# A change to a kernel

A Trainium2 kernel in Tile for eight cores. Each change is traced through the code before it is run; then its result is given, and at the end why.

## The inputs

From the reference program:

~~~python
D_MODEL = 1024
BATCH = 1
SEQ = 1024
DEPTH = 2
N_MIXERS = 2
N_CONV_LAYERS = (DEPTH + 1) // 2
N_GDN_LAYERS = DEPTH // 2
D_FF = 4 * D_MODEL
CONV_WIDTH = 31
GDN_HEADS = 8
GDN_HEAD_K = D_MODEL // GDN_HEADS
GDN_HEAD_V = D_MODEL // GDN_HEADS
GDN_KEY_DIM = GDN_HEADS * GDN_HEAD_K
GDN_VAL_DIM = GDN_HEADS * GDN_HEAD_V
GDN_QKV_DIM = 2 * GDN_KEY_DIM + GDN_VAL_DIM
GDN_IN_DIM = GDN_QKV_DIM + GDN_VAL_DIM + 2 * GDN_HEADS
SHORT_CONV_WIDTH = 4
CHUNK = 64
NORM_EPS = 1e-6
kernel_name = 'hybrid_conformer_conv_gated_deltanet_trunk'
~~~

The reference program's inputs, by name, type and shape, before any split over the cores:

~~~text
x: bfloat16 [1, 1024, 1024]
norm_mix_g: bfloat16 [2, 1024]
norm_ffn_g: bfloat16 [2, 1024]
final_norm_g: bfloat16 [1024]
cv_w_pw1: bfloat16 [1, 1024, 2048]
cv_b_pw1: bfloat16 [1, 2048]
cv_w_dw: bfloat16 [1, 31, 1024]
cv_b_dw: bfloat16 [1, 1024]
cv_ln_g: bfloat16 [1, 1024]
cv_ln_b: bfloat16 [1, 1024]
cv_w_pw2: bfloat16 [1, 1024, 1024]
cv_b_pw2: bfloat16 [1, 1024]
gdn_w_in: bfloat16 [1, 1024, 4112]
gdn_conv_w: bfloat16 [1, 4, 3072]
gdn_a_log: bfloat16 [1, 8]
gdn_dt_bias: bfloat16 [1, 8]
gdn_norm_g: bfloat16 [1, 128]
gdn_w_out: bfloat16 [1, 1024, 1024]
mlp_w1: bfloat16 [2, 1024, 4096]
mlp_w2: bfloat16 [2, 4096, 1024]
~~~

## The kernel

This version passes the check below.

~~~python
from concourse import mybir
import concourse.bass as bass
bf = mybir.dt.bfloat16
f32 = mybir.dt.float32
ACT = mybir.ActivationFunctionType
OP = mybir.AluOpType
G8 = [list(range(8))]
AC = ("core_a", "core_b", "hbm")
EPS = 1e-6
def input_shard_spec():
    return {
        "cv_w_dw": (None, None, AC),
        "cv_b_dw": (None, AC),
        "mlp_w1": (None, None, AC),
        "mlp_w2": (None, AC, None),
    }
def kernel(tc, ins, outs):
    nc = tc.nc
    out = outs[0]
    V, S, T, P = nc.vector, nc.scalar, nc.tensor, nc.gpsimd
    with tc.sbuf_pool(name="sb", bufs=1) as sb, tc.sbuf_pool(name="wk", bufs=2) as wk, \
            tc.psum_pool(name="ps", bufs=8) as pp, tc.manual_schedule(engines={mybir.EngineType.PE}):
        def bank(dt=f32, n=512):
            return pp.tile([128, n], dt, tag="b", name="bank")
        pid = nc.sync.partition_id()
        xt = sb.tile([128, 1024], bf, name="xt")
        for h in range(2):
            nc.sync.dma_start(out=xt[64 * h:64 * h + 64, :], in_=ins["x"][0][bass.ds(pid * 64 + h * 512, 64), :])
        wp1 = wk.tile([128, 8, 2, 128], bf, name="wp1", tag="zt")
        for j in range(2):
            nc.sync.dma_start(out=wp1[:, :, j, :], in_=ins["cv_w_pw1"][0][:, bass.ds(pid * 128 + j * 1024, 128)].rearrange("(k p) n -> p k n", p=128))
        NV = 103
        vr = sb.tile([NV, 128], bf, name="vr")
        def rows(q, r, n, ap):
            q.dma_start(out=vr[r:r + n, :], in_=ap)
        rows(S, 0, 16, ins["norm_mix_g"].rearrange("l (k p) -> (l k) p", p=128))
        rows(S, 71, 31, ins["cv_w_dw"][0])
        rows(S, 56, 1, ins["cv_b_dw"][:, :])
        for j in range(2):
            rows(nc.sync, 57 + j, 1, ins["cv_b_pw1"][:, bass.ds(pid * 128 + 1024 * j, 128)])
        rows(S, 16, 16, ins["norm_ffn_g"].rearrange("l (k p) -> (l k) p", p=128))
        rows(S, 32, 8, ins["cv_ln_g"][0].rearrange("(k p) -> k p", p=128))
        rows(S, 40, 8, ins["cv_ln_b"][0].rearrange("(k p) -> k p", p=128))
        rows(S, 48, 8, ins["cv_b_pw2"][0].rearrange("(k p) -> k p", p=128))
        for j in range(3):
            rows(nc.sync, 59 + 4 * j, 4, ins["gdn_conv_w"][0][:, bass.ds(pid * 128 + j * 1024, 128)])
        rows(S, 102, 1, ins["gdn_norm_g"][:, :])
        hp = sb.tile([128, 2], bf, name="hp")
        nc.sync.dma_start(out=hp[:, 0:1], in_=ins["gdn_dt_bias"][0][bass.ds(pid, 1)].partition_broadcast(128))
        nc.sync.dma_start(out=hp[:, 1:2], in_=ins["gdn_a_log"][0][bass.ds(pid, 1)].partition_broadcast(128))
        fg = sb.tile([128, 1024], bf, name="fg")
        nc.sync.dma_start(out=fg[:], in_=ins["final_norm_g"][:].partition_broadcast(128))
        idb = sb.tile([128, 128], bf, name="idb")
        idf = sb.tile([128, 128], f32, name="idf")
        for t in (idb, idf):
            P.memset(t[:], 0.0)
            P.affine_select(out=t[:], in_=t[:], pattern=[[-1, 128]], compare_op=OP.not_equal, fill=1.0, base=0, channel_multiplier=1)
        on1k = sb.tile([128, 128], bf, name="on1k")
        P.memset(on1k[:], 1.0 / 1024)
        on128 = sb.tile([128, 128], bf, name="on128")
        P.memset(on128[:], 1.0 / 128)
        ones = sb.tile([128, 128], bf, name="ones")
        P.memset(ones[:], 1.0)
        epst = sb.tile([128, 1], f32, name="epst")
        P.memset(epst[:], EPS)
        vc = sb.tile([128, NV], f32, name="vc")
        def bc(ap, shape):
            return ap.to_broadcast(shape)
        def fold(w, r, eng=V, after=None):
            for k in range(8):
                i = eng.tensor_scalar(out=w[:, k], in0=w[:, k], scalar1=vc[:, r + k:r + k + 1], scalar2=None, op0=OP.mult)
                if after is not None:
                    sched_after(i, after)
        last = [None]
        def SA(**kw):
            last[0] = S.activation(**kw)
            return last[0]
        def norm(hT, h, onesm, name):
            sq = wk.tile([128, 512], bf, name="nsq")
            SA(out=sq[:], in_=hT[:, h], func=ACT.Square)
            ps = bank()
            for k in range(8):
                T.matmul(ps[:, 0:64], lhsT=onesm[:], rhs=sq[:, k * 64:(k + 1) * 64], start=k == 0, stop=k == 7)
            sd = wk.tile([128, 64], f32, name="nsd")
            SA(out=sd[:], in_=ps[:, 0:64], func=ACT.Ln, bias=epst[:])
            rs = wk.tile([128, 64], f32, name="nrs")
            SA(out=rs[:], in_=sd[:], func=ACT.Exp, scale=-0.5)
            hn = wk.tile([128, 512], bf, name="nhn")
            V.tensor_tensor(out=hn[:].rearrange("p (k t) -> p k t", k=8), in0=hT[:, h].rearrange("p (k t) -> p k t", k=8),
                            in1=bc(rs[:].unsqueeze(1), [128, 8, 64]), op=OP.mult)
            return hn
        def allgather(src, h):
            dst = wk.tile([128, 8, 8, 64], bf, name=f"ag{h}", bufs=1)
            d = dst[:].rearrange("p r k t -> p r (k t)")
            with tc.collective(replica_groups=G8, shared_outs=[d], sems=1) as cc:
                inc = cc.remote_dma_broadcast_einops(d, src[:], remote_sem=cc.sems[0], repeat="R p f -> S p R f")
                cc.wait_inc(cc.sems[0], inc, acquire=[d])
            return dst
        def alltoall(src, dst):
            with tc.collective(replica_groups=G8, shared_outs=[dst], sems=1) as cc:
                inc = cc.remote_dma_broadcast_einops(dst, src, remote_sem=cc.sems[0], rearrange="R p S f -> S p R f")
                cc.wait_inc(cc.sems[0], inc, acquire=[dst])
        def new_h():
            return sb.tile([128, 2, 512], f32, name="hT", tag="hT", bufs=2)
        def sched_after(i, j):
            tc.add_manual_dep(i.ins, j.ins.name if hasattr(j, "ins") else j.name, mybir.DependencyInfo(mybir.DependencyClass.NoSync, mybir.DependencyReason.DATA), reason="order")
        gate = []
        def gated(d):
            tc.add_manual_dep(d.ins, gate[0].ins.name, mybir.DependencyInfo(mybir.DependencyClass.Sync, mybir.DependencyReason.DATA), reason="load after")
        def drain(*gens):
            for g in gens:
                for _ in g:
                    pass
        def weave(main, *fillers):
            fs = list(fillers)
            for n in main:
                for _ in range(n or 0):
                    while fs:
                        try:
                            next(fs[0])
                            break
                        except StopIteration:
                            fs.pop(0)
            return fs
        def preload(func=None):
            i = S.preload_act_table(func) if func else S.preload_act_table_set("natural_log_exp_and_others")
            if last[0] is not None:
                sched_after(i, last[0])
            last[0] = i
        preload()
        def warm(n):
            ps = bank()
            for _ in range(n):
                T.matmul(ps[:], lhsT=idb[:], rhs=xt[:, 0:512], start=True, stop=True)
        px = bank(bf, 1024)
        for k in range(8):
            T.transpose(px[:, k * 128:(k + 1) * 128], xt[:, k * 128:(k + 1) * 128], idb[:])
        h0 = new_h()
        for h, f in enumerate((V.tensor_copy, S.copy)):
            f(h0[:, h].rearrange("p (k t) -> p k t", k=8), px[:].rearrange("p (k h t) -> p h k t", k=8, h=2)[:, h])
        ub = sb.tile([128, 32 + 1024], bf, name="ub")
        V.memset(ub[:, 0:32], 0.0)
        ags = [allgather(norm(h0, h, on1k, "a"), h) for h in range(2)]
        pv = bank(bf, 1024)
        T.transpose(pv[:, 0:NV], vr[:], idb[0:NV, 0:NV])
        V.tensor_copy(vc[:], pv[:, 0:NV])
        fold(wp1, 0)
        dg = wk.tile([128, 31, 128], bf, name="dg", tag="rv", bufs=1)
        for k in range(31):
            V.tensor_scalar(out=dg[:, k, :], in0=idb[:], scalar1=vc[:, 71 + k:72 + k], scalar2=None, op0=OP.mult)
        preload(ACT.Sigmoid)
        warm(10)
        for h in range(2):
            ag = ags[h]
            pa, pg = bank(), bank()
            for j, ps in ((1, pg), (0, pa)):
                for k in range(8):
                    T.matmul(ps[:], lhsT=wp1[:, k, j, :], rhs=ag[:, :, k, :], start=k == 0, stop=k == 7)
            sg = wk.tile([128, 512], bf, name="sg", tag="rl")
            sgi = SA(out=sg[:], in_=pg[:], func=ACT.Sigmoid, bias=vc[:, 58:59])
            if h == 0:
                gate[:] = [sgi]
            V.scalar_tensor_tensor(out=ub[:, 32 + 512 * h:544 + 512 * h], in0=pa[:], scalar=vc[:, 57:58], in1=sg[:], op0=OP.add, op1=OP.mult)
        preload()
        wp2 = sb.tile([128, 8, 1024], bf, name="wp2", tag="wsq")
        gated(nc.sync.dma_start(out=wp2[:], in_=ins["cv_w_pw2"][0].rearrange("(k p) n -> p k n", p=128)))
        w1 = [sb.tile([128, 8, 512], bf, name="w1_0", tag="w1"), None]
        w2 = [sb.tile([128, 4, 1024], bf, name="w2_0", tag="w2"), None]
        def load_w1(l):
            gated(nc.sync.dma_start(out=w1[l][:], in_=ins["mlp_w1"][l].rearrange("(k p) n -> p k n", p=128)))
        def load_w2(l):
            gated(nc.sync.dma_start(out=w2[l][:], in_=ins["mlp_w2"][l].rearrange("(k p) n -> p k n", p=128)))
        h0b = new_h()
        V.tensor_tensor(out=h0b[:].rearrange("p h (k t) -> p h k t", k=8), in0=h0[:].rearrange("p h (k t) -> p h k t", k=8),
                        in1=bc(vc[:, 48:56].unsqueeze(1).unsqueeze(3), [128, 2, 8, 64]), op=OP.add)
        crs = [None, None]
        def conv(h):
            ps = bank()
            for k in range(31):
                T.matmul(ps[:], lhsT=dg[:, k, :], rhs=ub[:, 2 + k + 512 * h:514 + k + 512 * h], start=k == 0, stop=k == 30)
                if k % 4 == 3:
                    yield
            cs = wk.tile([128, 8, 64], bf, name="cs")
            SA(out=cs[:], in_=ps[:].rearrange("p (s t) -> p s t", s=8), func=ACT.Identity, bias=vc[:, 56:57])
            crs[h] = wk.tile([128, 8, 64], bf, name="cr")
            alltoall(cs[:], crs[h][:])
        tri = sb.tile([128, 128], f32, name="tri")
        onesf = sb.tile([128, 128], f32, name="onesf")
        mneg = sb.tile([128, 2, 128], bf, name="mneg")
        bd = sb.tile([128, 8, 128], bf, name="bd")
        nm = sb.tile([128, 7, 128], bf, name="nm")
        nm1T = sb.tile([128, 128], bf, name="nm1T")
        gd = sb.tile([128, 12, 128], bf, name="gd")
        Yall = sb.tile([128, 6, 4, 128], bf, name="Yall")
        dtb = sb.tile([128, 1], f32, name="dtb")
        lgb = sb.tile([128, 2, 8, 64], bf, name="lgb")
        nea = sb.tile([128, 1], f32, name="nea")
        def consts():
            gated(P.tensor_copy(lgb[:], bc(vc[:, 32:48].rearrange("p (w k) -> p w k", w=2).unsqueeze(3), [128, 2, 8, 64])))
            gated(P.memset(tri[:], 1.0))
            P.affine_select(out=tri[:], in_=tri[:], pattern=[[1, 128]], compare_op=OP.is_ge, fill=0.0, base=0, channel_multiplier=-1)
            gated(P.memset(onesf[:], 1.0))
            gated(P.memset(mneg[:], 0.0))
            for w in range(2):
                P.affine_select(out=mneg[:, w, :], in_=mneg[:, w, :], pattern=[[1, 128]], compare_op=OP.is_ge, fill=-1e30, base=w - 1, channel_multiplier=-1)
            gated(P.memset(bd[:], 1.0))
            for l in range(7):
                b = 1 << l
                v = bd[:, l, :].rearrange("p (c b) -> p c b", b=b)
                P.affine_select(out=v, in_=v, pattern=[[-b, 128 // b], [0, b]], compare_op=OP.is_ge, fill=0.0, base=0, channel_multiplier=1)
                P.affine_select(out=v, in_=v, pattern=[[b, 128 // b], [0, b]], compare_op=OP.is_ge, fill=0.0, base=b - 1, channel_multiplier=-1)
            V.tensor_tensor(out=nm[:], in0=bd[:, 0:7, :], in1=bd[:, 1:8, :], op=OP.subtract)
            P.affine_select(out=nm[:], in_=nm[:], pattern=[[0, 7], [-1, 128]], compare_op=OP.is_ge, fill=0.0, base=0, channel_multiplier=1)
            V.tensor_tensor(out=nm1T[:], in0=bd[:, 0, :], in1=bd[:, 1, :], op=OP.subtract)
            P.affine_select(out=nm1T[:], in_=nm1T[:], pattern=[[1, 128]], compare_op=OP.is_ge, fill=0.0, base=0, channel_multiplier=-1)
            for k in range(12):
                V.tensor_scalar(out=gd[:, k, :], in0=idb[:], scalar1=vc[:, 59 + k:60 + k], scalar2=None, op0=OP.mult)
            V.memset(Yall[:], 0.0)
            gated(V.tensor_copy(dtb[:], hp[:, 0:1]))
            gated(SA(out=nea[:], in_=hp[:, 1:2], func=ACT.Exp))
            V.tensor_scalar(out=nea[:], in0=nea[:], scalar1=-1.0, scalar2=None, op0=OP.mult)
        consts()
        drain(conv(0))
        sls = [None, None]
        wg = sb.tile([128, 8, 4, 128], bf, name="wg")
        wab = sb.tile([128, 8, 16], bf, name="wab")
        def ln_silu(h):
            cr = crs[h]
            pm = bank()
            for s in range(8):
                T.matmul(pm[:, 0:64], lhsT=on1k[:], rhs=cr[:, s, :], start=s == 0, stop=s == 7)
            xc = wk.tile([128, 8, 64], bf, name="xc")
            gate[:] = [V.tensor_tensor(out=xc[:], in0=cr[:], in1=bc(pm[:, 0:64].unsqueeze(1), [128, 8, 64]), op=OP.subtract)]
            sq = wk.tile([128, 8, 64], bf, name="lsq", tag="nsq")
            SA(out=sq[:], in_=xc[:], func=ACT.Square)
            yield 2
            pv2 = bank()
            for s in range(8):
                T.matmul(pv2[:, 0:64], lhsT=on1k[:], rhs=sq[:, s, :], start=s == 0, stop=s == 7)
            sd = wk.tile([128, 64], f32, name="lsd")
            SA(out=sd[:], in_=pv2[:, 0:64], func=ACT.Ln, bias=epst[:])
            rs = wk.tile([128, 64], f32, name="lrs")
            SA(out=rs[:], in_=sd[:], func=ACT.Exp, scale=-0.5)
            V.tensor_tensor(out=xc[:], in0=xc[:], in1=bc(rs[:].unsqueeze(1), [128, 8, 64]), op=OP.mult)
            preload(ACT.Silu)
            V.tensor_tensor(out=xc[:], in0=xc[:], in1=lgb[:, 0], op=OP.mult)
            V.tensor_tensor(out=xc[:], in0=xc[:], in1=lgb[:, 1], op=OP.add)
            sls[h] = wk.tile([128, 8, 64], bf, name="sl")
            SA(out=sls[h][:], in_=xc[:], func=ACT.Silu)
            preload()
            yield 9
        h1 = new_h()
        mags = [None, None]
        def square_mm(w, src, hin, hout, h):
            po = bank()
            for m in range(8):
                for s in range(8):
                    T.matmul(po[:, m * 64:(m + 1) * 64], lhsT=w[:, s, m * 128:(m + 1) * 128], rhs=src[:, s, :], start=s == 0, stop=s == 7)
                if m % 2:
                    yield
            V.tensor_tensor(out=hout[:, h], in0=po[:], in1=hin[:, h], op=OP.add)
            mags[h] = allgather(norm(hout, h, on1k, "m"), h)
            yield 3
        zts, sds, rvs = {}, {}, {}
        def up(l, h, ag):
            zts[h] = wk.tile([128, 4, 512], bf, name="zt")
            for m in range(4):
                ps = bank()
                for k in range(8):
                    T.matmul(ps[:], lhsT=w1[l][:, k, m * 128:(m + 1) * 128], rhs=ag[:, :, k, :], start=k == 0, stop=k == 7)
                    if k == 3:
                        yield
                r = wk.tile([128, 512], bf, name="rl")
                gate[:] = [SA(out=r[:], in_=ps[:], func=ACT.Relu)]
                V.tensor_tensor(out=zts[h][:, m, :], in0=r[:], in1=r[:], op=OP.mult)
                yield
        def down(l, h):
            sds[h] = wk.tile([128, 8, 8, 64], bf, name="sd", bufs=1)
            for m in range(8):
                ps = bank()
                for k in range(4):
                    T.matmul(ps[:], lhsT=w2[l][:, k, m * 128:(m + 1) * 128], rhs=zts[h][:, k, :], start=k == 0, stop=k == 3)
                (V.tensor_copy if m % 2 else S.copy)(sds[h][:, :, m, :], ps[:].rearrange("p (s t) -> p s t", s=8))
                yield
            rvs[h] = wk.tile([128, 8, 512], bf, name="rv", bufs=1)
            alltoall(sds[h][:].rearrange("p s m t -> p s (m t)"), rvs[h][:])
        def fold_in(hin, hout, h, after):
            ps = bank()
            for r in range(8):
                T.matmul(ps[:], lhsT=idb[:], rhs=rvs[h][:, r, :], start=r == 0, stop=r == 7)
            V.tensor_tensor(out=hout[:, h], in0=ps[:], in1=hin[:, h], op=OP.add)
            after(hout, h)
        def steps(g, n):
            for _ in range(n):
                next(g)
        cB = conv(1)
        for _ in range(4):
            next(cB)
        rest = weave(ln_silu(0), cB)
        load_w1(0)
        drain(*rest)
        drain(square_mm(wp2, sls[0], h0b, h1, 0))
        fold(w1[0], 16)
        drain(ln_silu(1))
        load_w2(0)
        uA = up(0, 0, mags[0])
        steps(uA, 3)
        drain(square_mm(wp2, sls[1], h0b, h1, 1))
        drain(uA)
        gags = [None, None]
        def after_mlp0(h2, h):
            gags[h] = allgather(norm(h2, h, on1k, "g"), h)
        for j in range(4):
            gated(nc.sync.dma_start(out=wg[:, :, j, :], in_=ins["gdn_w_in"][0][:, bass.ds(pid * 128 + j * 1024, 128)].rearrange("(k p) n -> p k n", p=128)))
        gated(nc.sync.dma_start(out=wab[:], in_=ins["gdn_w_in"][0][:, 4096:4112].rearrange("(k p) n -> p k n", p=128)))
        drain(down(0, 0))
        h2 = new_h()
        uB = up(0, 1, mags[1])
        steps(uB, 6)
        fold_in(h1, h2, 0, after_mlp0)
        drain(uB)
        fold(wg, 8)
        wa = sb.tile([128, 8, 2], bf, name="wa")
        vpid = V.partition_id()
        for w in range(2):
            V.tensor_tensor(out=wa[:, :, w:w + 1], in0=wab[:, :, bass.ds(vpid + 8 * w, 1)], in1=vc[:, 8:16].unsqueeze(2), op=OP.mult)
        drain(down(0, 1))
        pb = sb.tile([128, 3, 4 + 1024], bf, name="pb", tag="t6")
        V.memset(pb[:, :, 0:4], 0.0)
        wo = sb.tile([128, 8, 1024], bf, name="wo", tag="wsq")
        St = sb.tile([128, 8, 128], bf, name="St")
        def b1(ap, n=4):
            return bc(ap.unsqueeze(1), [128, n, 128])
        class Gdn:
            def __init__(s, c):
                s.c = c
                s.kq = None
            def tile(s, shape, dt, name, **kw):
                return wk.tile(shape, dt, name=name, **kw)
            def proj(s, js):
                ag = gags[s.c]
                for j in js:
                    ps = bank()
                    for k in range(8):
                        T.matmul(ps[:], lhsT=wg[:, k, j, :], rhs=ag[:, :, k, :], start=k == 0, stop=k == 7)
                        if k == 3:
                            yield
                    if j < 3:
                        V.tensor_copy(pb[:, j, 4 + 512 * s.c:516 + 512 * s.c], ps[:])
                    else:
                        s.zs = s.tile([128, 512], bf, "zs")
                        s.last = SA(out=s.zs[:], in_=ps[:], func=ACT.Silu)
                    yield
            def gates(s):
                ag = gags[s.c]
                pa = bank()
                for i in range(4):
                    for k in range(8):
                        for j in range(2):
                            T.matmul(pa[64 * j:64 * j + 64, 2 * i:2 * i + 2], lhsT=ag[:, 2 * i + j, k, :], rhs=wa[:, k, :], start=k == 0, stop=k == 7)
                    if i % 2:
                        yield
                pav = pa[:, 0:8].rearrange("p (i w) -> p w i", w=2)
                ga = s.tile([128, 2, 4], f32, "ga")
                V.tensor_scalar(out=ga[:, 0, :], in0=pav[:, 0, :], scalar1=dtb[:], scalar2=None, op0=OP.add)
                V.tensor_scalar(out=ga[:, 1, :], in0=pav[:, 1, :], scalar1=-1.0, scalar2=None, op0=OP.mult)
                gn = s.tile([128, 2, 4], f32, "gn")
                V.scalar_tensor_tensor(out=gn[:], in0=ga[:], scalar=-1.0, in1=ga[:], op0=OP.mult, op1=OP.min)
                SA(out=gn[:], in_=gn[:], func=ACT.Exp)
                SA(out=gn[:], in_=gn[:], func=ACT.Ln, bias=1.0)
                V.scalar_tensor_tensor(out=gn[:], in0=ga[:], scalar=0.0, in1=gn[:], op0=OP.max, op1=OP.add)
                gg = s.tile([128, 4], f32, "gg")
                V.tensor_scalar(out=gg[:], in0=gn[:, 0, :], scalar1=nea[:], scalar2=None, op0=OP.mult)
                s.lb = s.tile([128, 4], f32, "lb")
                V.tensor_scalar(out=s.lb[:], in0=gn[:, 1, :], scalar1=-1.0, scalar2=None, op0=OP.mult)
                yield
                pG = bank()
                T.matmul(pG[:, 0:4], lhsT=tri[:], rhs=gg[:], start=True, stop=True)
                T.matmul(pG[:, 4:8], lhsT=onesf[:], rhs=gg[:], start=True, stop=True, skip_group_check=True)
                s.G = s.tile([128, 2, 4], f32, "G")
                V.tensor_copy(s.G[:], pG[:, 0:8].rearrange("p (w i) -> p w i", w=2))
                yield
            def conv(s, js):
                c = s.c
                if s.kq is None:
                    s.kq = s.tile([128, 4, 2, 128], bf, "kq")
                    s.vt = s.tile([128, 4, 128], bf, "vt")
                for j in js:
                    dst = (s.kq[:, :, 1, :], s.kq[:, :, 0, :], s.vt[:])[j]
                    ps = bank()
                    for k in range(4):
                        T.matmul(ps[:], lhsT=gd[:, 4 * j + k, :], rhs=pb[:, j, 1 + k + 512 * c:1 + k + 512 * c + 512], start=k == 0, stop=k == 3)
                    s.last = SA(out=dst, in_=ps[:].rearrange("p (n t) -> p n t", n=4), func=ACT.Silu)
                    yield
            def prep(s):
                kq = s.kq
                s.sk = s.tile([128, 4, 2, 128], bf, "sk", bufs=1)
                V.tensor_tensor(out=s.sk[:], in0=kq[:], in1=kq[:], op=OP.mult)
                s.pkk = bank()
                for n in range(4):
                    T.matmul(s.pkk[:, 128 * n:128 * n + 128], lhsT=kq[:, n, 0, :], rhs=kq[:, n, 0, :], start=True, stop=True)
                yield 1
                pc = bank()
                for n in range(4):
                    for w in range(2):
                        T.matmul(pc[:, 2 * n + w:2 * n + w + 1], lhsT=s.sk[:, n, w, :], rhs=ones[:, 0:1], start=True, stop=True)
                lr = s.tile([128, 4, 2], f32, "lr")
                SA(out=lr[:], in_=pc[:, 0:8].rearrange("p (n w) -> p n w", w=2), func=ACT.Ln, bias=epst[:])
                Gc, Gl, lb = s.G[:, 0, :], s.G[:, 1, :], s.lb[:]
                s.ck = ck = s.tile([128, 4], f32, "ck")
                V.scalar_tensor_tensor(out=ck[:], in0=lr[:, :, 0], scalar=-0.5, in1=Gc, op0=OP.mult, op1=OP.subtract)
                rk = s.tile([128, 4, 4], f32, "rk")
                s.rq = rq = s.tile([128, 4], f32, "rq")
                tmp = s.tile([128, 4], f32, "tmp")
                V.tensor_tensor(out=tmp[:], in0=Gc, in1=lb, op=OP.add)
                V.scalar_tensor_tensor(out=rk[:, 0, :], in0=lr[:, :, 0], scalar=-0.5, in1=tmp[:], op0=OP.mult, op1=OP.add)
                V.scalar_tensor_tensor(out=rq[:], in0=lr[:, :, 1], scalar=-0.5, in1=Gc, op0=OP.mult, op1=OP.add)
                V.tensor_scalar(out=rq[:], in0=rq[:], scalar1=-2.4260151319598084, scalar2=None, op0=OP.add)
                P.tensor_copy(rk[:, 1, :], lb)
                P.tensor_tensor(out=rk[:, 2, :], in0=Gl, in1=ck[:], op=OP.add)
                P.tensor_copy(rk[:, 3, :], Gl)
                yield 2
                pk = bank()
                for n in range(4):
                    T.matmul(pk[:, 128 * n:128 * n + 128], lhsT=bc(rk[:, 0, n:n + 1], [128, 128]), rhs=idf[:], start=n == 0, stop=False, skip_group_check=True)
                T.matmul(pk[:], lhsT=idb[:], rhs=b1(mneg[:, 0, :]), start=False, stop=True, skip_group_check=True)
                Ek = s.tile([128, 4, 128], f32, "Ek", bufs=1)
                for n in range(4):
                    SA(out=Ek[:, n, :], in_=pk[:, 128 * n:128 * n + 128], func=ACT.Exp, bias=ck[:, n:n + 1])
                s.MT = s.tile([128, 4, 128], bf, "MT")
                V.tensor_tensor(out=s.MT[:], in0=s.pkk[:].rearrange("p (n t) -> p n t", n=4), in1=Ek[:], op=OP.mult)
                s.X = s.tile([128, 4, 128], bf, "X")
                s.XT = s.tile([128, 4, 128], bf, "XT")
                V.tensor_tensor(out=s.XT[:], in0=s.MT[:], in1=b1(nm1T[:]), op=OP.mult)
                V.tensor_tensor(out=s.XT[:], in0=s.XT[:], in1=b1(idb[:]), op=OP.add)
                yield 3
                pt = bank(bf, 1024)
                for n in range(4):
                    T.transpose(pt[:, 128 * n:128 * n + 128], s.XT[:, n, :], idb[:])
                S.copy(s.X[:], pt[:, 0:512].rearrange("p (n t) -> p n t", n=4))
                s.ex = s.tile([128, 4, 4], f32, "ex")
                SA(out=s.ex[:], in_=rk[:], func=ACT.Exp)
                yield 1
            def prep2(s):
                kq, ex = s.kq, s.ex
                s.TQ = s.tile([128, 4, 2, 128], bf, "TQ")
                s.VK = s.tile([128, 4, 2, 128], bf, "VK")
                s.DQ = s.tile([128, 4, 2, 128], f32, "DQ", bufs=1)
                pt = bank(bf, 1024)
                for n in range(4):
                    T.transpose(pt[:, 128 * n:128 * n + 128], s.vt[:, n, :], idb[:])
                    T.transpose(pt[:, 512 + 128 * n:512 + 128 * n + 128], kq[:, n, 0, :], idb[:])
                def e4(i):
                    return bc(ex[:, i, :].unsqueeze(2), [128, 4, 128])
                pv_, pk_ = (pt[:, 512 * i:512 * i + 512].rearrange("p (n t) -> p n t", n=4) for i in range(2))
                V.tensor_tensor(out=s.VK[:, :, 0, :], in0=pv_, in1=e4(1), op=OP.mult)
                V.tensor_tensor(out=s.VK[:, :, 1, :], in0=pk_, in1=e4(0), op=OP.mult)
                V.tensor_tensor(out=s.TQ[:, :, 1, :], in0=pk_, in1=e4(2), op=OP.mult)
                yield
                pqk = bank()
                for n in range(4):
                    T.matmul(pqk[:, 128 * n:128 * n + 128], lhsT=kq[:, n, 0, :], rhs=kq[:, n, 1, :], start=True, stop=True)
                pq = bank()
                for n in range(4):
                    T.matmul(pq[:, 128 * n:128 * n + 128], lhsT=bc(s.rq[:, n:n + 1], [128, 128]), rhs=idf[:], start=n == 0, stop=False, skip_group_check=True)
                er = s.tile([128, 4, 128], f32, "er")
                SA(out=er[:], in_=pq[:].rearrange("p (n t) -> p n t", n=4), func=ACT.Exp)
                V.tensor_tensor(out=s.DQ[:, :, 0, :], in0=kq[:, :, 1, :], in1=er[:], op=OP.mult)
                yield
                T.matmul(pq[:], lhsT=idb[:], rhs=b1(mneg[:, 1, :]), start=False, stop=True, skip_group_check=True)
                Eq = s.tile([128, 4, 128], f32, "Eq", bufs=1)
                for n in range(4):
                    SA(out=Eq[:, n, :], in_=pq[:, 128 * n:128 * n + 128], func=ACT.Exp, bias=s.ck[:, n:n + 1])
                V.tensor_tensor(out=s.TQ[:, :, 0, :], in0=pqk[:].rearrange("p (n t) -> p n t", n=4), in1=Eq[:], op=OP.mult)
                P.tensor_tensor(out=s.DQ[:, :, 1, :], in0=b1(idf[:]), in1=e4(3), op=OP.mult)
                yield
            def inv(s):
                X, XT, MT = s.X, s.XT, s.MT
                for l in range(1, 7):
                    b = 1 << l
                    def half(ap, w):
                        return ap.rearrange("p n (q w b) -> p n q w b", w=2, b=b)[:, :, :, w, :]
                    def packed(ap):
                        return ap[:, 0:256].rearrange("p (n q b) -> p n q b", n=4, b=b)
                    Y = Yall[:, l - 1]
                    p1 = bank()
                    for i in range(4):
                        T.matmul(packed(p1)[:, i], lhsT=MT[:, i, :], rhs=half(X[:], 0)[:, i], start=True, stop=True)
                    V.tensor_tensor(out=half(Y, 0), in0=packed(p1), in1=bc(half(nm[:, l, :].unsqueeze(1), 0), [128, 4, 64 // b, b]), op=OP.mult)
                    yield 1
                    if l < 6:
                        p2 = bank()
                        for i in range(4):
                            T.matmul(packed(p2)[:, i], lhsT=XT[:, i, :], rhs=half(Y, 0)[:, i], start=True, stop=False)
                            T.matmul(packed(p2)[:, i], lhsT=idb[:], rhs=half(X[:], 0)[:, i], start=False, stop=True)
                    p3 = bank()
                    for i in range(4):
                        T.matmul(packed(p3)[:, i], lhsT=Y[:, i, :], rhs=half(XT[:], 1)[:, i], start=True, stop=True)
                    V.tensor_tensor(out=half(XT[:], 1), in0=packed(p3), in1=half(XT[:], 1), op=OP.add)
                    if l < 6:
                        S.copy(half(X[:], 0), packed(p2))
                    yield 1
            def post(s):
                s.UW = s.tile([128, 4, 2, 128], bf, "UW")
                s.QP = s.tile([128, 4, 2, 128], bf, "QP")
                s.BB = s.tile([128, 4, 128], f32, "BB")
                UW, QP, BB = s.UW, s.QP, s.BB
                def w2v(ps):
                    return ps[:].rearrange("p (n w t) -> p n w t", n=2, w=2)
                for g in range(2):
                    ps = bank()
                    for i in range(2):
                        n = 2 * g + i
                        T.matmul(ps[:, 256 * i:256 * i + 256], lhsT=s.XT[:, n, :], rhs=s.VK[:, n, :, :], start=True, stop=True)
                    (S.copy if g else V.tensor_copy)(UW[:, 2 * g:2 * g + 2], w2v(ps))
                yield 1
                pbb = bank()
                for g in range(2):
                    ps = bank()
                    for i in range(2):
                        n = 2 * g + i
                        T.matmul(ps[:, 256 * i:256 * i + 256], lhsT=UW[:, n, 1, :], rhs=s.TQ[:, n, :, :], start=True, stop=True)
                    V.tensor_tensor(out=QP[:, 2 * g:2 * g + 2], in0=s.DQ[:, 2 * g:2 * g + 2], in1=w2v(ps), op=OP.subtract)
                    for i in range(2):
                        n = 2 * g + i
                        T.matmul(pbb[:, 128 * n:128 * n + 128], lhsT=s.TQ[:, n, 1, :], rhs=UW[:, n, 0, :], start=True, stop=True, skip_group_check=True)
                S.copy(BB[:], pbb[:].rearrange("p (n t) -> p n t", n=4))
                yield 1
            def scan(s):
                for i in range(4):
                    n = 4 * s.c + i
                    if n == 7:
                        break
                    if n == 0:
                        V.tensor_copy(St[:, 1, :], s.BB[:, 0, :])
                        continue
                    ps = bank()
                    T.matmul(ps[:, 0:128], lhsT=s.QP[:, i, 1, :], rhs=St[:, n, :], start=True, stop=True)
                    V.tensor_tensor(out=St[:, n + 1, :], in0=ps[:, 0:128], in1=s.BB[:, i, :], op=OP.add)
                    yield 1
            def out(s):
                po = bank()
                for i in range(4):
                    n = 4 * s.c + i
                    T.matmul(po[:, 128 * i:128 * i + 128], lhsT=s.UW[:, i, 0, :], rhs=s.TQ[:, i, 0, :], start=True, stop=n == 0, skip_group_check=True)
                    if n:
                        T.matmul(po[:, 128 * i:128 * i + 128], lhsT=St[:, n, :], rhs=s.QP[:, i, 0, :], start=False, stop=True, skip_group_check=True)
                sq = wk.tile([128, 512], bf, name="osq", tag="nsq")
                SA(out=sq[:], in_=po[:], func=ACT.Square)
                yield 1
                ps = bank()
                T.matmul(ps[:], lhsT=on128[:], rhs=sq[:], start=True, stop=True)
                sd = s.tile([128, 512], f32, "osd")
                SA(out=sd[:], in_=ps[:], func=ACT.Ln, bias=epst[:])
                SA(out=sd[:], in_=sd[:], func=ACT.Exp, scale=-0.5)
                V.tensor_tensor(out=sd[:], in0=po[:], in1=sd[:], op=OP.mult)
                ys = s.tile([128, 8, 64], bf, "ys")
                s.lastv = V.scalar_tensor_tensor(out=ys[:].rearrange("p s t -> p (s t)"), in0=sd[:], scalar=vc[:, 102:103], in1=s.zs[:], op0=OP.mult, op1=OP.mult)
                s.yr = s.tile([128, 8, 64], bf, "yr")
                alltoall(ys[:], s.yr[:])
                yield 3
        A, B = Gdn(0), Gdn(1)
        def chain(*gens):
            for g in gens:
                yield from g
        def silus(g, js, z):
            preload(ACT.Silu)
            yield from g.conv(js)
            if z:
                yield from g.proj((3,))
            g.last = last[0]
            preload()
        drain(A.proj((1, 0)), A.gates())
        fold_in(h1, h2, 1, after_mlp0)
        drain(A.proj((2,)), silus(A, (1, 0, 2), True))
        gate[:] = [A.last]
        for m in range(2):
            gated(nc.sync.dma_start(out=wo[:, :, 512 * m:512 * m + 512], in_=ins["gdn_w_out"][0][:, 512 * m:512 * m + 512].rearrange("(k p) n -> p k n", p=128)))
        w1[1] = sb.tile([128, 8, 512], bf, name="w1_1", tag="w1")
        w2[1] = sb.tile([128, 4, 1024], bf, name="w2_1", tag="w2")
        load_w1(1)
        load_w2(1)
        f = weave(A.prep(), B.proj((1, 0, 2)), B.gates(), A.prep2(), silus(B, (1, 0, 2), True))
        f = weave(A.inv(), *f)
        h3 = new_h()
        f = weave(chain(A.post(), A.scan(), A.out()), *f, B.prep(), B.inv())
        fold(w1[1], 24, after=A.lastv)
        f = weave(chain(*f), square_mm(wo, A.yr, h2, h3, 0), B.prep2())
        drain(*f)
        uA, dA = up(1, 0, mags[0]), down(1, 0)
        f = weave(chain(B.post(), B.scan(), B.out()), uA, dA)
        if uA in f:
            f.remove(uA)
            drain(uA)
        steps(dA, 4)
        drain(square_mm(wo, B.yr, h2, h3, 1))
        drain(dA)
        ov = out[0].rearrange("(h r p) f -> h p r f", p=64, h=2)
        fin = sb.tile([64, 2, 1024], bf, name="fin")
        def after_mlp1(h4, h):
            hn = norm(h4, h, on1k, "f")
            pt = bank(bf, 1024)
            for k in range(8):
                T.transpose(pt[0:64, 128 * k:128 * k + 128], hn[:, k * 64:(k + 1) * 64], idb[:])
            V.tensor_tensor(out=fin[:, h], in0=pt[0:64, :], in1=fg[0:64, :], op=OP.mult)
            og = sb.tile([64, 8, 1024], bf, name="og", tag="wsq")
            with tc.collective(replica_groups=G8, shared_outs=[og[:]], sems=1) as cc:
                inc = cc.remote_dma_broadcast_einops(og[:], fin[:, h], remote_sem=cc.sems[0], repeat="R p f -> S p R f")
                cc.wait_inc(cc.sems[0], inc, acquire=[og[:]])
            nc.sync.dma_start(out=ov[h], in_=og[:])
        h4 = new_h()
        uB = up(1, 1, mags[1])
        steps(uB, 6)
        fold_in(h3, h4, 0, after_mlp1)
        drain(uB, down(1, 1))
        fold_in(h3, h4, 1, after_mlp1)
~~~

## The check

Each version is built for the chip and then run in the instruction-level simulator with its race detector on. The run must end, and the outputs must be finite and agree with the reference within bounds. A version can fail by a data race, a semaphore race, a deadlock, NaN or inf, wrong values, a read of memory that it has not written, or a refusal by the build. The simulator fills memory that was never written with NaN and refuses most reads of bytes that still belong to an earlier tile. Tile gives a tile its slot at its first write; tiles of one tag take their slots in the order in which the code first writes them, while other ready work may be reordered; a deadlock over slots is found when the kernel is built.

## Change 1, to the kernel above

~~~diff
--- before.py
+++ after.py
@@ -274,16 +274,20 @@
                 gate[:] = [SA(out=r[:], in_=ps[:], func=ACT.Relu)]
                 V.tensor_tensor(out=zts[h][:, m, :], in0=r[:], in1=r[:], op=OP.mult)
                 yield
-        def down(l, h):
-            sds[h] = wk.tile([128, 8, 8, 64], bf, name="sd", bufs=1)
+        def down(l, h, split=1):
+            w = 8 // split
+            sds[h] = wk.tile([128, split, 8, w, 64], bf, name="sd", bufs=1)
+            rvs[h] = wk.tile([128, split, 8, 64 * w], bf, name="rv", bufs=1)
             for m in range(8):
                 ps = bank()
                 for k in range(4):
                     T.matmul(ps[:], lhsT=w2[l][:, k, m * 128:(m + 1) * 128], rhs=zts[h][:, k, :], start=k == 0, stop=k == 3)
-                (V.tensor_copy if m % 2 else S.copy)(sds[h][:, :, m, :], ps[:].rearrange("p (s t) -> p s t", s=8))
+                (V.tensor_copy if m % 2 else S.copy)(sds[h][:, m // w, :, m % w, :], ps[:].rearrange("p (s t) -> p s t", s=8))
+                if m % w == w - 1:
+                    g = m // w
+                    alltoall(sds[h][:, g].rearrange("p s m t -> p s (m t)"), rvs[h][:, g])
                 yield
-            rvs[h] = wk.tile([128, 8, 512], bf, name="rv", bufs=1)
-            alltoall(sds[h][:].rearrange("p s m t -> p s (m t)"), rvs[h][:])
+            rvs[h] = [rvs[h][:, g] for g in range(split)] if split > 1 else rvs[h][:, 0]
         def fold_in(hin, hout, h, after):
             ps = bank()
             for r in range(8):
@@ -419,6 +423,7 @@
                 P.tensor_copy(rk[:, 1, :], lb)
                 P.tensor_tensor(out=rk[:, 2, :], in0=Gl, in1=ck[:], op=OP.add)
                 P.tensor_copy(rk[:, 3, :], Gl)
+                s.ex = s.tile([128, 4, 4], f32, "ex")
                 yield 2
                 pk = bank()
                 for n in range(4):
@@ -429,6 +434,7 @@
                     SA(out=Ek[:, n, :], in_=pk[:, 128 * n:128 * n + 128], func=ACT.Exp, bias=ck[:, n:n + 1])
                 s.MT = s.tile([128, 4, 128], bf, "MT")
                 V.tensor_tensor(out=s.MT[:], in0=s.pkk[:].rearrange("p (n t) -> p n t", n=4), in1=Ek[:], op=OP.mult)
+                SA(out=s.ex[:], in_=rk[:], func=ACT.Exp)
                 s.X = s.tile([128, 4, 128], bf, "X")
                 s.XT = s.tile([128, 4, 128], bf, "XT")
                 V.tensor_tensor(out=s.XT[:], in0=s.MT[:], in1=b1(nm1T[:]), op=OP.mult)
@@ -438,8 +444,6 @@
                 for n in range(4):
                     T.transpose(pt[:, 128 * n:128 * n + 128], s.XT[:, n, :], idb[:])
                 S.copy(s.X[:], pt[:, 0:512].rearrange("p (n t) -> p n t", n=4))
-                s.ex = s.tile([128, 4, 4], f32, "ex")
-                SA(out=s.ex[:], in_=rk[:], func=ACT.Exp)
                 yield 1
             def prep2(s):
                 kq, ex = s.kq, s.ex
@@ -570,9 +574,10 @@
                 yield from g.proj((3,))
             g.last = last[0]
             preload()
-        drain(A.proj((1, 0)), A.gates())
-        fold_in(h1, h2, 1, after_mlp0)
-        drain(A.proj((2,)), silus(A, (1, 0, 2), True))
+        def sumB():
+            fold_in(h1, h2, 1, after_mlp0)
+            yield
+        drain(A.proj((1, 0, 2)), silus(A, (1, 0, 2), True), A.gates())
         gate[:] = [A.last]
         for m in range(2):
             gated(nc.sync.dma_start(out=wo[:, :, 512 * m:512 * m + 512], in_=ins["gdn_w_out"][0][:, 512 * m:512 * m + 512].rearrange("(k p) n -> p k n", p=128)))
@@ -580,7 +585,7 @@
         w2[1] = sb.tile([128, 4, 1024], bf, name="w2_1", tag="w2")
         load_w1(1)
         load_w2(1)
-        f = weave(A.prep(), B.proj((1, 0, 2)), B.gates(), A.prep2(), silus(B, (1, 0, 2), True))
+        f = weave(A.prep(), sumB(), A.prep2(), B.proj((1, 0, 2)), B.gates(), silus(B, (1, 0, 2), True))
         f = weave(A.inv(), *f)
         h3 = new_h()
         f = weave(chain(A.post(), A.scan(), A.out()), *f, B.prep(), B.inv())
@@ -597,20 +602,35 @@
         drain(dA)
         ov = out[0].rearrange("(h r p) f -> h p r f", p=64, h=2)
         fin = sb.tile([64, 2, 1024], bf, name="fin")
-        def after_mlp1(h4, h):
-            hn = norm(h4, h, on1k, "f")
+        def finish(h, pieces):
+            hb = wk.tile([128, 512], bf, name="hb", tag="nhn")
+            sq = wk.tile([128, 512], bf, name="fsq", tag="nsq")
+            ps = bank()
+            n = 512 // len(pieces)
             pt = bank(bf, 1024)
+            for g, rv in enumerate(pieces):
+                c = slice(n * g, n * g + n)
+                for r in range(8):
+                    T.matmul(ps[:, c], lhsT=idb[:], rhs=rv[:, r, :], start=r == 0, stop=r == 7, skip_group_check=True)
+                V.tensor_tensor(out=hb[:, c], in0=ps[:, c], in1=h3[:, h, c], op=OP.add)
+                SA(out=sq[:, c], in_=hb[:, c], func=ACT.Square)
             for k in range(8):
-                T.transpose(pt[0:64, 128 * k:128 * k + 128], hn[:, k * 64:(k + 1) * 64], idb[:])
-            V.tensor_tensor(out=fin[:, h], in0=pt[0:64, :], in1=fg[0:64, :], op=OP.mult)
+                T.transpose(pt[0:64, 128 * k:128 * k + 128], hb[:, k * 64:(k + 1) * 64], idb[:])
+            pm = bank()
+            for k in range(8):
+                T.matmul(pm[0:64, 0:1], lhsT=sq[:, k * 64:(k + 1) * 64], rhs=on1k[:, 0:1], start=k == 0, stop=k == 7)
+            rs = wk.tile([64, 1], f32, name="frs")
+            SA(out=rs[:], in_=pm[0:64, 0:1], func=ACT.Ln, bias=epst[0:64])
+            SA(out=rs[:], in_=rs[:], func=ACT.Exp, scale=-0.5)
+            V.scalar_tensor_tensor(out=fin[:, h], in0=pt[0:64, :], scalar=rs[:], in1=fg[0:64, :], op0=OP.mult, op1=OP.mult)
             og = sb.tile([64, 8, 1024], bf, name="og", tag="wsq")
             with tc.collective(replica_groups=G8, shared_outs=[og[:]], sems=1) as cc:
                 inc = cc.remote_dma_broadcast_einops(og[:], fin[:, h], remote_sem=cc.sems[0], repeat="R p f -> S p R f")
                 cc.wait_inc(cc.sems[0], inc, acquire=[og[:]])
             nc.sync.dma_start(out=ov[h], in_=og[:])
-        h4 = new_h()
         uB = up(1, 1, mags[1])
         steps(uB, 6)
-        fold_in(h3, h4, 0, after_mlp1)
-        drain(uB, down(1, 1))
-        fold_in(h3, h4, 1, after_mlp1)
+        finish(0, [rvs[0]])
+        drain(uB, down(1, 1, 2))
+        warm(6)
+        finish(1, rvs[1])
~~~

### Trace

**Step 1. The hunks.**
- `down`: takes `split`. `sds[h]` becomes [128, split, 8, w, 64] and `rvs[h]` becomes [128, split, 8, 64*w], tags "sd" and "rv", one buffer each. There is one `alltoall` per group, and `rvs[h]` ends as an AP or a list of APs.
- `prep`: the `tile()` call for `s.ex` moves up before `yield 2`. Its Exp moves up from the last segment to just after `s.MT`.
- `sumB`: `fold_in(h1, h2, 1, after_mlp0)` becomes a generator with one yield. `A.gates()` moves behind `silus(A, ...)`.
- Weave: fillers become `sumB(), A.prep2(), B.proj, B.gates, silus(B)`.
- Tail: `finish` replaces `after_mlp1`; it uses tags "nhn", "nsq", the new "frs", and banks `ps`, `pt`, `pm`. `h4` goes. `down(1, 1, 2)` and `warm(6)` appear.

**Step 2. `down` with split=1.** Here w = 8. For m=0, the slice is `sds[h][:, 0, :, 0, :]`, shape [128, 8, 64]; for m=3 it is index 3; for m=7 it is index 7, and `m % w == 7` fires the single `alltoall`. The source is `sds[h][:, 0].rearrange("p s m t -> p s (m t)")`, shape [128, 8, 512]; the destination `rvs[h][:, 0]` has the same shape. The exchange is now traced before the eighth yield rather than after it.

Is `rvs[h]` converted before `fold_in` indexes it? `drain(down(0, 0))` and `drain(down(0, 1))` exhaust the generator, so its last line runs and `rvs[h][:, r, :]` sees [128, 8, 512].

**Step 3. `down(1, 1, 2)`.** Now w = 4. m=0 writes [:, 0, :, 0, :]; m=3 writes [:, 0, :, 3, :] and sends group 0; m=4 writes [:, 1, :, 0, :]; m=7 sends group 1. Each piece is [128, 8, 256]. Bytes per partition stay 8192 for both tiles. The "rv" slot was last read by `finish(0, [rvs[0]])`, traced before this generator starts, so the slot request follows its last reader in trace order. How the collective orders peers' writes into a reused slot is inside the builder and is not printed.

**Step 4. The stepping of `dA`.** `B.post` yields 1+1, `B.scan` yields three ones (n=7 breaks), and `B.out` yields 1+3, which makes 9. `uA` takes 8; the ninth call pops it and advances `dA` to 1. `steps(dA, 4)` brings it to 5 of 8 yields, so no StopIteration escapes, and `drain(dA)` finishes it.

**Step 5. Moving `A.gates()` behind `silus`.** `s.G` and `s.lb` are first read in `prep`, which starts after this drain. `gates` uses Exp and Ln after the closing `preload()` in `silus`, so the set is the natural-log/exp one. `g.last` is taken before that. `gags[0]` exists. Nothing in this hunk is read too early.

**Step 6. The weave, by hand.** `weave` runs `next(fs[0])` n times per main yield, and on StopIteration pops the filler and tries the next one within the same trip.

`A.prep()` reaches `yield 1` after `s.pkk`. One trip: `next(sumB)` runs `fold_in` and stops at its only yield. `rvs[1]` and `h2` exist; `gags[1]` is set.

`A.prep()` resumes and builds `lr`, `ck`, `rk`, `rq`. Then `s.ex = s.tile([128, 4, 4], f32, "ex")` makes a tile object, and it reaches `yield 2`.

Trip 1 of that yield: `next(sumB)` raises StopIteration, `fs.pop(0)` removes it, and the `while` loop calls `next` on `A.prep2()`. Its first segment therefore runs here. Trip 2 runs its second segment.

**Step 7. What does the first segment of `prep2` read?** It starts with `kq, ex = s.kq, s.ex`. The attribute exists, thanks to the moved `tile()` call, so there is no Python error. `s.vt` and `s.kq` were written by `A.conv`. Then come three vector instructions:

`V.tensor_tensor(out=s.VK[:, :, 0, :], in0=pv_, in1=e4(1), op=OP.mult)`, and the same with `e4(0)` and `e4(2)`. Each `e4(i)` is `ex[:, i, :]`.

Who writes `ex` under that name? The only writer is `SA(out=s.ex[:], in_=rk[:], func=ACT.Exp)`. In the new text it stands after `s.MT`, hence after `yield 2` is resumed. Both trips finish before that resumption, so the three reads are traced before the only write.

**Step 8. Can scheduling repair the order?** Dependencies follow traced accesses: a read with no earlier write has no producer, and the later Exp becomes a write-after-read against it. So the Exp must wait for the multiplications, and no legal reordering puts it first. `A.ex` is also the first tile of tag "ex", so no earlier contents of that tag exist, and its slot is given only at the first write, which the read precedes.

In the passing text, the first weave has 7 trips; `B.proj` takes 6 and `B.gates` the seventh, so `prep2` began only after all of `prep`. That separation is gone.

**Step 9. The other early uses in `prep2`.** Segment 2 reads `s.rq` and `idf`, both written before `yield 2`. Segment 3 runs in the first trip of `yield 3`; it reads `s.ck` and `e4(3)`, and by then the Exp has been traced. The damage is limited to rows 0, 1 and 2 of `ex` in segment 1.

**Step 10. `finish`.** For h=1, n = 256. Group 1's `start` clears the bank's written bits, but group 0's eight matmuls are complete by then and bits, not data, are cleared, as the Trainium skill's PSUM page states. `pm[0:64, 0:1]` has a [128, 64] stationary operand and a [128, 1] moving one, giving the mean square per token. `rs` is [64, 1], matching `pt[0:64, :]` and `fg[0:64, :]`; the only PSUM tensor input is `pt`. `hb` and `sq` are fully written before the transposes. Nothing fails here.

**Step 11. Weighing.** One fault is certain on every schedule: `A.prep2` multiplies by `s.ex` before its sole writer. The forecast is a refusal or NaN detection at a read of never-written memory. A deadlock over the missing slot, or a builder refusal, is a less likely form of the same fault, since how the builder treats a read before the first write is not printed.

Verdict before the run: it reads memory that it has not written, or goes out of bounds (chance of passing: 4 in 100).

### Result

The version read memory that it had not written, or went out of bounds.

~~~text
concourse.bass_interp.WorkerFailure: Worker process crashed during simulation: 1 (exit code 1), 2 (exit code 1), 3 (exit code 1), 4 (exit code 1), 5 (exit code 1), 6 (exit code 1), 7 (exit code 1), 8 (exit code 1)
Worker 1 raised RuntimeError: Attempt to read data for sbuf tensor ex_1179 (id: 120) accessed memory that's uninitialized
(The other workers' errors are in this exception's `raised`, and on stderr.)
~~~

## Trying a fix

Step 7 found it: `ex_1179` in the message is tag "ex", `A.prep2` reads `e4(1)`, `e4(0)` and `e4(2)`, and the Exp after `s.MT` is traced too late. A repair can write `s.ex` before `yield 2`; `rk` is complete there, and the weave stays.

~~~diff
--- before.py
+++ after.py
@@ -425,4 +425,5 @@
                 P.tensor_copy(rk[:, 3, :], Gl)
                 s.ex = s.tile([128, 4, 4], f32, "ex")
+                SA(out=s.ex[:], in_=rk[:], func=ACT.Exp)
                 yield 2
                 pk = bank()
@@ -435,5 +436,4 @@
                 s.MT = s.tile([128, 4, 128], bf, "MT")
                 V.tensor_tensor(out=s.MT[:], in0=s.pkk[:].rearrange("p (n t) -> p n t", n=4), in1=Ek[:], op=OP.mult)
-                SA(out=s.ex[:], in_=rk[:], func=ACT.Exp)
                 s.X = s.tile([128, 4, 128], bf, "X")
                 s.XT = s.tile([128, 4, 128], bf, "XT")
~~~

All four rows of `rk` are written before the moved Exp, and the Exp is traced before either trip of `yield 2`, so every `e4` read has a producer. No tile is added. From `s.pkk` to its last read at `s.MT` eight banks are requested, which fits. The remaining risk is a fault hidden until now, most likely the two exchanges into one `rv` tile or the new `finish`; neither shows an error on reading. Chance of passing: 88 in 100.

The patched version passed the check.

The pass confirms that writing `s.ex` before `yield 2` removes the uninitialized read, and no second fault showed in the simulator; the patched version was not run on a chip. The patch cures the fault. It gives up only the Exp's place behind `s.MT`, and keeps the new weave, the split exchange and `finish`, which passed together and were not tested one by one.

## Why change 1 failed

A `tile()` call writes nothing, and the order in which the generators are traced decides whether a read has a producer; the code and the message bear this out. Before the change, the fillers ahead of `A.prep2` used up every trip of `A.prep`, so all its writes came first. On a chip the failing version's multiplies would take whatever bytes lie there, so nothing makes the values right (not run).

The trace in hindsight. Steps 6 and 7 decided it, and they hold: the count of yields put the first segment of `prep2` at the first trip of `yield 2`. The result settles the doubt in step 11: the build raised neither a deadlock over the missing slot nor a refusal, and the simulator met the read. Step 3 rested on collective code that is not printed. The patched version keeps the split exchange and `finish`, so in the simulator those places cause no failure; the chip is not run.

To carry over. When a generator is placed earlier in a weave, count the yields of the main generator and of the fillers in front of it to find where each of its segments is traced. Check that whatever a segment reads has been written, not merely allocated, by code traced before that read, whichever generator does the writing.
